# A change to a kernel

A Trainium2 kernel in raw Bass. Each change is traced through the code before it is run; then its result is given, and at the end why.

## The inputs

From the reference program:

~~~python
D_MODEL = 1024
BATCH = 1
SEQ = 128
DEPTH = 2
DEC_BATCH = 1
DEC_SEQ = 512
PAST_LEN = 128
GRID_W = 64
D_HYENA = 512
HYENA_ORDER = 2
HYENA_POS_BANDS = 16
HYENA_POS_DIM = 1 + 2 * HYENA_POS_BANDS
HYENA_FILTER_HIDDEN = 64
HYENA_WINDOW_SHIFT = 0.05
N_HEADS = 8
N_KV_HEADS = 2
HEAD_DIM = 64
ATT_Q = N_HEADS * HEAD_DIM
ATT_KV = N_KV_HEADS * HEAD_DIM
Q_BLOCK = 128
ROPE_THETA = 10000.0
D_SCONV = 512
N_BRANCH = 3
N_EXPERTS = 16
EXPERT_FF = 512
CAPACITY_FACTOR = 2
NORM_EPS = 1e-6
HY_COLS = (HYENA_ORDER + 1) * D_HYENA
ATT_COLS = ATT_Q + 2 * ATT_KV
SC_COLS = 3 * D_SCONV
GATE_COLS = N_BRANCH * D_MODEL
D_IN = HY_COLS + ATT_COLS + SC_COLS + GATE_COLS
F32 = jnp.float32
kernel_name = 'hybrid_diffusion_hyena_gqa_shortconv_ecmoe_step'
~~~

The reference program's inputs, by name, type and shape:

~~~text
x_prompt: float32 [1, 128, 1024]
x_sample: float32 [1, 512, 1024]
cache_k: float32 [1, 2, 128, 2, 64]
cache_v: float32 [1, 2, 128, 2, 64]
c: float32 [1, 1024]
c_ctx: float32 [1024]
mod_w: float32 [2, 1024, 6144]
mod_b: float32 [2, 6144]
norm1_w: float32 [2, 1024]
norm2_w: float32 [2, 1024]
w_in: float32 [2, 1024, 6912]
hy_short_w: float32 [2, 3, 1536]
hy_short_b: float32 [2, 1536]
hy_w1: float32 [2, 33, 64]
hy_b1: float32 [2, 64]
hy_w2: float32 [2, 64, 64]
hy_b2: float32 [2, 64]
hy_w3: float32 [2, 64, 2048]
hy_b3: float32 [2, 2048]
hy_decay: float32 [2, 2048]
hy_bias: float32 [2, 2, 512]
q_norm_w: float32 [2, 64]
k_norm_w: float32 [2, 64]
sc_w: float32 [2, 3, 512]
sc_b: float32 [2, 512]
w_br_a: float32 [2, 512, 1024]
w_br_b: float32 [2, 512, 1024]
w_br_c: float32 [2, 512, 1024]
w_o: float32 [2, 1024, 1024]
router_w: float32 [2, 1024, 16]
exp_w_gate: float32 [2, 16, 1024, 512]
exp_w_up: float32 [2, 16, 1024, 512]
exp_w_down: float32 [2, 16, 512, 1024]
~~~

## The kernel

This version passes the check below. Parts that the changes do not touch are left out, as marked.

~~~python
from contextlib import ExitStack
import concourse.bass as bass
import numpy as np
from concourse import mybir
ACT = mybir.ActivationFunctionType
ALU = mybir.AluOpType
AX = mybir.AxisListType
F32 = mybir.dt.float32
F32R = mybir.dt.float32r
P = 128
D = 1024
KC = D // P
DEPTH = 2
LI, LS = 128, 512
T = LI + LS
NT = T // P
GROUPS = ((0, 0, LI), (1, LI, T))
HALVES = ((0, T // 2), (T // 2, T))
FRONT, BACK, BACK_R = 56 * 256, 85 * 256 + 128, 50 * 256
DH = 512
NE = 16
EPS = 1e-6
SHIFT = 0.05
HD = 64
NQ, NKV = 8, 2
QK = (NQ + NKV) * HD
QKV = QK + NKV * HD
PAST = 128
POS = 33
FH = 64
CAP = (2 * LI // NE, 2 * LS // NE)
SLOTS = CAP[0] + CAP[1]
ITEM = 2048
SLOT = 4
N_MOD, N_FILT, N_HY, N_SC, N_QKV, N_GATE, N_BR, N_WO, N_EXP = 24, 3, 6, 6, 3, 12, 6, 4, 96
P_MOD = 1
P_DFT = P_MOD + N_MOD
# ... lines 38 to 41 left out
P_BR = P_GATE + N_GATE
P_WO = P_BR + N_BR
P_EXP = P_WO + N_WO
ITEMS = P_EXP + N_EXP
# ... lines 46 to 55 left out
def build(nc, a):
    with ExitStack() as ctx:
        def sb(name, shape):
            return ctx.enter_context(nc.sbuf_tensor(name, shape, F32))
        def sem(name):
            return ctx.enter_context(nc.semaphore(name))
        ring = sb("ring", [P, SLOT, ITEM])
        X = sb("X", [P, KC, T])
        ident = sb("ident", [P, P])
# ... lines 65 to 71 left out
        csi = sb("csi", [P, 2, P])
        cfi = sb("cfi", [P, 2, P])
# ... lines 74 to 77 left out
        cs = sb("cs", [P, KC, 32])
# ... lines 79 to 95 left out
        back = sb("back", [P, BACK])
        ps = ctx.enter_context(nc.psum_tensor("ps", [P, 8, 512], F32))
        def region(kb, shape, parts=P, r=False):
            n = int(np.prod(shape))
            o = int(kb * 256)
            if o < FRONT:
                mem, size = (front_r if r else front), FRONT
            else:
                mem, size, o = (back_r if r else back), (BACK_R if r else BACK), o - FRONT
            assert o + n <= size, (kb, shape)
            v = mem[0:parts, o:o + n]
            names = "abcd"[:len(shape)]
            if len(shape) == 1:
                return v
            return v.rearrange(f"p ({' '.join(names)}) -> p {' '.join(names)}",
                               **{names[i]: shape[i] for i in range(len(shape) - 1)})
        def region_r(kb, shape):
            return region(kb, shape, r=True)
        W2 = region_r(40, [2, 2, 1024])
        zfeat = region(88, [T], POS)
        w3 = region(91, [2048], FH + 1)
# ... lines 117 to 127 stand in the diff
        u_tm, x1_tm = region(86, [NT, DH]), region(96, [NT, DH])
        qkv = region(106, [NT, QKV])
        raw, cv = region(121, [2, T + 3]), region(126.25, [2, T + 1])
        ubuf, rstd = region(131.5, [2, T]), region(131.5, [T])
        sgb = region(136.5, [2, T])
        prep, prep2 = region(121, [2, QK]), region(126.25, [2, QK])
        qT, kT, qj = region(0, [4, T]), region(10, [P + PAST + LS]), region(13, [T])
# ... lines 135 to 144 stand in the diff
        sgin, mtmp = region(106, [4, T]), region(116, [2, T])
        h, sq2, rstd2 = region(0, [KC, T]), region(56, [KC, T]), region(131.5, [T])
        h2_hi, h2_lo = region_r(20, [NT, D]), region_r(56, [NT, D])
        Ps, Pi = region_r(40, [4, NE * HD]), region_r(76, [NE, 32])
        PTs, PTc = region_r(78, [8, LS]), region_r(94, [4, P])
        xs = region(96, [KC, NE, SLOTS])
# ... lines 151 to 160 left out
        landed = [sem(f"item_landed{s}") for s in range(SLOT)]
        item_used = sem("item_used")
        phase = sem("phase")
        cond_in, consts = sem("cond_in"), sem("consts")
        waited = sem("waited")
        lay_net, lay = sem("network_loaded"), sem("layer_vectors")
        s_cs, s_csz = sem("silu_cond"), sem("cs_zeroed")
        modrow_sb, modcol_ready, modcol_read = sem("modrow_sb"), sem("modcol_ready"), sem("modcol_read")
        f_mm, f_arg, f_sin, f_win, f_winread = sem("f_mm"), sem("f_arg"), sem("f_sin"), sem("f_win"), sem("f_winread")
# ... lines 170 to 176 stand in the diff
        OP_Y, OP_M, OP_T = KC, KC + 12, KC + 12 + KC
        OP, OP_HI = OP_T, OP_T + 2 * NT
        o_hi, o_lo = sem("outputs_hi"), sem("outputs_lo")
        w_hi, w_lo = sem("weights_hi"), sem("weights_lo")
        chunk_ready = sem("chunk_ready")
        act_freed, dve_freed = sem("act_freed"), sem("dve_freed")
        conv_done, tr_ready, tr_evac, pads = sem("conv_done"), sem("tr_ready"), sem("tr_evac"), sem("pads_zeroed")
        prep_done = sem("prep_done")
        qs_ready, qrt = sem("q_squares"), sem("q_root")
        sg_ready, sg_free = sem("sg_ready"), sem("sg_free")
        sg_stored = [sem(f"sg_stored{i}") for i in range(2)]
        cache_st = sem("cache_stored")
        a_tr, a_trev, a_ctx = sem("a_tr"), sem("a_tr_evac"), sem("ctx_loaded")
        a_qj, a_s, a_max, a_exp, a_norm, a_pt, a_ptev, a_pv, a_pvev = (sem(n) for n in (
# ... lines 191 to 196 stand in the diff
            "r_lg", "r_sub", "r_exp", "r_aff", "r_affT", "r_aft", "r_mask", "r_maskT", "r_mt", "r_pos", "r_P"))
        t_ready, t_evac, g_ready, g_evac, g_zero = (sem(n) for n in (
            "t_ready", "t_evac", "g_ready", "g_evac", "yc_zeroed"))
        e_x, e_up, e_silu, e_hid, e_t, e_hidT, e_yev, e_ycev = (sem(n) for n in (
            "e_x", "e_up", "e_silu", "e_hid", "e_t", "e_hidT", "e_yev", "e_ycev"))
        e_hlo, e_whi, e_wlo, e_used = sem("e_hidT_lo"), sem("e_weights_hi"), sem("e_weights_lo"), sem("e_quarter_used")
        c_ready, c_read = sem("c_ready"), sem("c_read")
        out_st = sem("out_stored")
        block = ctx.enter_context(nc.Block())
        def apart(eng):
            eng.sem_inc(waited, 1)
# ... lines 208 to 211 left out
        def tok(b):
            return ps[:, 2 * b:2 * b + 2, :].rearrange("p a n -> p (a n)")[:, 384:1024]
# ... lines 214 to 217 left out
        def half_item(u):
# ... lines 219 to 222 left out
            kc = 4 if P_BR <= p < P_WO else KC
# ... lines 224 to 230 left out
        def wait_half_used(eng, l, u):
# ... lines 232 to 235 left out
            else:
                eng.wait_ge(mg_ready, l * MG + 24 + u - UNITS1 - 2 * N_BR + 1)
# ... lines 238 to 244 left out
        def freed_by(c):
            def kind(x):
                return "act" if x < 12 or (x - 12) % 6 < 2 or x >= 24 else "dve"
            me = kind(c)
            return me, sum(kind(x) == me for x in range(c + 1))
        A_FREED = 12 + 4 + 9
        def wait_chunk_freed(eng, l, c):
            who, n = freed_by(c)
            if who == "act":
                eng.wait_ge(act_freed, l * A_FREED + n)
            else:
                eng.wait_ge(dve_freed, l * 8 + n)
# ... lines 257 to 269 left out
        def _(sp):
            for s in range(SLOT):
                sp.dma_start(ring[:, s, :], a["stream"][s]).then_inc(landed[s], 16)
            with sp.Fori(1, LAPS * DEPTH) as lap:
                for s in range(SLOT):
                    sp.wait_ge(item_used, lap * SLOT + (s + 1 - SLOT))
                    sp.dma_start(ring[:, s, :], a["stream"][lap * SLOT + s]).then_inc(landed[s], 16)
        @block.gpsimd
        def _(pool):
            pairs = [(tneg, "tneg"), (cfi, "cfi"), (X, "x"), (onesm, "onesm"), (ident, "ident"), (rope, "rope"),
                     (csi, "csi"), (ones1, "ones1"), (utri, "utri"), (iota, "iota")]
            for dst, name in pairs:
                pool.dma_start(dst[:], a[name]).then_inc(consts, 16)
# ... lines 283 to 294 stand in the diff
                with pool.Fori(0, 12) as g:
                    for i in range(2):
# ... lines 297 to 307 left out
                apart(pool)
                end_phase(pool, l, 1)
# ... lines 310 to 321 stand in the diff
                    if n >= 4:
                        pool.wait_ge(mg_read, l * MG + n - 3)
                        apart(pool)
                    pool.dma_start(sgin[:, n % 4, :], a["gates"][8 * br + 4 * half + m]).then_inc(sg_in[n % 4], 16)
                for i in range(4, PHASES):
                    if i == 7:
                        pool.memset(yc, 0.0).then_inc(g_zero, 1)
                        with pool.Fori(0, NE // 4) as b:
                            for ee in range(4):
                                pool.wait_ge(item_used, l * ITEMS + b * 24 + (P_EXP + 6 * ee - 8))
# ... lines 332 to 338 left out
        def _(pe):
            def item(l, p, j=0):
                pe.wait_ge(landed[p % SLOT], l * (16 * LAPS) + j * 16 + 16 * (p // SLOT + 1))
                return ring[:, p % SLOT, :]
# ... lines 343 to 353 left out
            def half_ready(l, u):
                pe.wait_ge(w_lo, l * UNITS + u + 1)
                if u % 2:
                    pe.sem_inc(item_used, 1)
            def mean_square(l, src, n):
                for k in range(KC):
                    pe.wait_ge(s_sq, l * 16 + 8 * n + k + 1)
                    for c0, c1 in HALVES:
                        mm = pe.matmul(tokh(0)[:, c0:c1], onesm[:], src[:, k, c0:c1], start=k == 0, stop=k == KC - 1)
                mm.then_inc(s_ms, 1)
            for _ in range(4):
                pe.drain().then_inc(e_used, 1)
            pe.wait_ge(cond_in, 32)
            pe.wait_ge(s_cs, 1)
            for _ in range(2):
                pe.drain().then_inc(a_pv, 1)
            with pe.Fori(0, DEPTH) as l:
                def modulation(it):
                    def turn(s):
                        pe.wait_ge(modrow_sb, l * N_MOD + 4 * it + s + 5)
                        pe.wait_ge(modcol_read, l * N_MOD + 4 * it + s + 3)
                        for c in range(2):
                            mm = pe.matmul(ps[:, 2 + s % 2, 2 * c:2 * c + 2], mrow[:, s, P * c:P * c + P], sel[:],
# ... lines 377 to 389 left out
                def network(n):
                    apart(pe)
                    w, src = ((fw[0:POS, 0:FH], zfeat), (fw[:, FH:2 * FH], fh1))[n]
# ... lines 393 to 412 left out
                for t in range(NT):
                    taps(2 * t)
                    taps(2 * t + 1)
                    if t < 4:
# ... lines 417 to 435 stand in the diff
                def h_part(part, k):
                    return (h_hi, h_lo)[part][:, k, :]
                def transposes(c):
                    pe.wait_ge(conv_done, l * 12 + c + 1)
# ... lines 440 to 448 stand in the diff
                    if c >= 3:
                        wait_chunk_freed(pe, l, c - 3)
# ... lines 451 to 543 left out
                with pe.Fori(1, 3) as j:
                    heads(j, False, False)
                heads(3, False, True)
                for kt in range(NT):
                    values(3, 1, kt)
# ... lines 549 to 592 stand in the diff
                    if n % 2 == 0:
                        half_ready(l, UNITS1 + n // 2)
# ... lines 595 to 643 left out
                for n in range(3 * KC):
# ... lines 645 to 647 left out
                    bank = ps[:, n % 4, :]
# ... lines 649 to 728 left out
                for m in range(KC):
# ... lines 730 to 732 left out
                    tb = tok(m % 4)
# ... lines 734 to 745 left out
        def _(act):
            def copy(o, i):
                return act.activation(o, i, ACT.Copy)
            def split(l, u):
                p, src = half_item(u)
# ... lines 751 to 753 left out
            def split_first(l, u):
                p, src = half_item(u)
                act.wait_ge(landed[p % SLOT], l * (16 * LAPS) + 16 * (p // SLOT + 1))
                copy(half_dst(u, 0), src).then_inc(w_hi, 1)
            def norm(l, n, squares, root, dst):
# ... lines 759 to 765 left out
                for k in range(KC):
                    act.wait_ge(s_xn, l * 16 + 8 * n + k + 1)
                    for g, c0, c1 in GROUPS:
                        x = dst[:, k, c0:c1] if n else h_x[:, k, c0:c1]
                        ins = act.activation(dst[:, k, c0:c1], x, ACT.Identity, bias=mod[:, 24 * n + k, g:g + 1])
                    ins.then_inc(s_h if n else x_hi, 1)
# ... lines 772 to 775 left out
            act.activation(cs[:, :, 0:2], cond[:], ACT.Silu).then_inc(s_cs, 1)
# ... lines 777 to 779 left out
            act.drain().then_inc(e_ycev, 1)
            for _ in range(2):
                act.drain().then_inc(a_exp, 1)
            act.drain().then_inc(a_ptev, 1)
            act.drain().then_inc(a_pvev, 1)
            with act.Fori(0, DEPTH) as l:
                for dst, src in ((fw[:], a["fw"][l]), (zfeat, a["zfeat"])):
                    act.dma_start(dst, src).then_inc(lay_net, 16)
                for dst, src in ((vec[:], a["vec"][l]), (dec, a["decay"][l]), (fbias, a["fbias"][l]),
                                 (rw[:], a["router"][l]), (qkw[:], a["qkw"][l])):
                    act.dma_start(dst, src).then_inc(lay, 16)
                act.wait_ge(landed[0], l * (16 * LAPS) + 16)
                copy(w3, ring[0:FH + 1, 0, :]).then_inc(item_used, 1)
                def modulation(it):
                    for s in range(4):
                        act.wait_ge(item_used, l * ITEMS + P_MOD + 4 * it + s + 1)
                        act.wait_ge(modcol_read, l * N_MOD + 4 * it + s + 1)
                        copy(mrow[:, s, :], ps[:, s % 2, 0:256]).then_inc(modrow_sb, 1)
                def sine(n, dst):
                    act.wait_ge(f_arg, l * 2 + n + 1)
                    act.activation(dst[0:FH, :], farg, ACT.Sin).then_inc(f_sin, 1)
# ... lines 801 to 806 left out
                for t in range(NT):
                    if t:
                        act.wait_ge(f_tapsread, l * 10 + 2 * t)
# ... lines 810 to 823 stand in the diff
                def evac_tr(c):
                    act.wait_ge(tr_ready, l * 8 + c + 1)
                    dst = (u_tm, x1_tm)[c // 4][:, :, P * (c % 4):P * (c % 4) + P]
                    src = ps[:, 6:8, :].rearrange("p a n -> p (a n)")[:, 0:T].rearrange("p (t n) -> p t n", t=NT)
                    copy(dst, src).then_inc(tr_evac, 1)
# ... lines 829 to 859 left out
                def turn(it, last):
                    for n in range(8):
# ... lines 862 to 864 left out
                        p, src = half_item(32 + n)
# ... lines 866 to 878 left out
                def exp(j, u):
# ... lines 880 to 882 left out
                    src = ps[:, 2 * (u % 2):2 * (u % 2) + 2, :].rearrange("p a n -> p (a n)")[:, 0:n]
# ... lines 884 to 911 left out
                with act.Fori(1, 3) as j:
                    heads(j, False, False)
# ... lines 914 to 919 stand in the diff
                    copy(m_hi[c // 4][:, c % 4, :], merged[:, c, :]).then_inc(x_hi, 1)
                for br in range(3):
                    if br < 2:
                        split_first(l, UNITS1 + br)
                    for k in range(4):
                        copy(Y_hi[:, br, k, :], Y3[:, br, k, :]).then_inc(x_hi, 1)
# ... lines 926 to 952 left out
                with act.Fori(0, NE // 4) as b:
                    for ee in range(4):
# ... lines 955 to 963 left out
                        def quarter_hi(v):
                            p, src = quarter_item(ee, v)
# ... lines 966 to 988 left out
        def _(dve):
            settle = dve.drain
            def split(l, u):
                src = half_item(u)[1]
                dve.wait_ge(w_hi, l * UNITS + u + 1)
                dve.tensor_tensor(half_dst(u, 1), src, half_dst(u, 0).bitcast(F32), ALU.subtract).then_inc(w_lo, 1)
            def norm(l, n, root, dst):
                def lo(k):
                    dve.wait_ge(x_hi, l * OP_HI + k + 1)
                    for g, c0, c1 in GROUPS:
                        ins = dve.scalar_tensor_tensor(out=h_lo[:, k, c0:c1], in0=h_x[:, k, c0:c1],
# ... lines 1000 to 1006 left out
                for k in range(KC):
                    for g, c0, c1 in GROUPS:
                        ins = dve.scalar_tensor_tensor(out=dst[:, k, c0:c1], in0=X[:, k, c0:c1],
# ... lines 1010 to 1016 left out
            def residual(src, k, gate):
                for g, c0, c1 in GROUPS:
                    ins = dve.scalar_tensor_tensor(out=X[:, k, c0:c1], in0=src[:, c0:c1],
                                                   scalar=mod[:, gate + k, g:g + 1], in1=X[:, k, c0:c1],
                                                   op0=ALU.mult, op1=ALU.add)
                return ins
            dve.memset(cs[:], 0.0)
            dve.memset(eps[:], EPS)
            settle().then_inc(s_csz, 1)
            for _ in range(SLOT):
                settle().then_inc(modcol_read, 1)
            settle().then_inc(e_yev, 1)
            with dve.Fori(0, DEPTH) as l:
                dve.wait_ge(lay_net, l * 32 + 32)
                dve.wait_ge(lay, l * 80 + 80)
                dve.memset(fh2[FH:FH + 1, :], 1.0).then_inc(f_ones, 1)
                dve.tensor_scalar(win, dec, -1.0, None, ALU.mult)
                settle()
                dve.tensor_tensor(dec, dec, win, ALU.max).then_inc(f_dec, 1)
                def modulation(it):
                    for s in range(4):
                        dve.wait_ge(modcol_ready, l * N_MOD + 4 * it + s + 1)
                        n = 8 * it + 2 * s
                        dve.tensor_tensor(mod[:, n:n + 2, :],
                                          ps[:, 2 + s % 2, 0:4].rearrange("p (c g) -> p c g", c=2),
                                          vec[:, n:n + 2].unsqueeze(2).to_broadcast([P, 2, 2]),
                                          ALU.add).then_inc(modcol_read, 1)
# ... lines 1044 to 1056 left out
                def taps(n):
# ... lines 1058 to 1070 left out
                    ins = dve.tensor_tensor(fb[:, t, o, :], fdir[:, 1, :], fdir[:, 0, :], ALU.subtract)
                    if t <= 1:
                        settle()
                        ins = dve.tensor_tensor(fa[0:1, t, o, :], fa[0:1, t, o, :], fbias[:, o, :], ALU.add)
                    ins.then_inc(f_tapsread, 1)
# ... lines 1076 to 1080 left out
                for t in range(NT):
                    taps(2 * t)
                    taps(2 * t + 1)
# ... lines 1084 to 1089 stand in the diff
                                             .to_broadcast([P, KC, 2]),
                                             op0=ALU.add, op1=ALU.mult)
                end_phase(dve, l, 0)
                dve.wait_ge(consts, N_CONSTS)
                for b in range(2):
                    for c0 in (0, LI + 1, T + 2):
                        ins = dve.memset(raw[:, b, c0:c0 + 1], 0.0)
                ins.then_inc(pads, 1)
# ... lines 1098 to 1100 left out
                def conv(dst, src, w, bias):
                    dve.tensor_scalar(dst, src(1), vec[:, w + 1:w + 2], vec[:, bias:bias + 1], ALU.mult, ALU.add)
                    for tap in (0, 2):
                        settle()
                        ins = dve.scalar_tensor_tensor(out=dst, in0=src(tap), scalar=vec[:, w + tap:w + tap + 1],
                                                       in1=dst, op0=ALU.mult, op1=ALU.add)
                    return ins
                for c in range(24):
# ... lines 1109 to 1111 left out
                    if c < 12:
# ... lines 1113 to 1116 left out
                        ins = conv(cv[:, b, :], lambda i: raw[:, b, i:i + T + 1], V_HYW + 3 * c, V_HYB + c)
# ... lines 1118 to 1130 left out
                    if (c - 12) % 6 < 4:
                        dve.wait_ge(act_freed, l * A_FREED + freed_by(12 + 6 * ((c - 12) // 6) + b)[1])
                        for c0, c1, x in pieces:
                            ins = dve.tensor_tensor(raw[:, b, 1 + c0 + x:1 + c1 + x], tokh(c % 3)[:, c0:c1],
# ... lines 1135 to 1138 left out
                    else:
                        for c0, c1, x in pieces:
                            ins = dve.tensor_tensor(Y3[:, 2, j, c0:c1], tokh(c % 3)[:, c0:c1],
# ... lines 1142 to 1195 left out
                def row_max(j, u):
# ... lines 1197 to 1199 left out
                    src = ps[:, 2 * (u % 2):2 * (u % 2) + 2, :].rearrange("p a n -> p (a n)")[:, 0:n]
# ... lines 1201 to 1226 left out
                with dve.Fori(0, 3) as j:
                    heads(j, False)
                heads(3, True)
                end_phase(dve, l, 2)
# ... lines 1231 to 1254 stand in the diff
                        dve.wait_ge(x_hi, l * OP_HI + OP_Y + 4 * br + k + 1)
                        dve.tensor_tensor(Y_lo[:, br, k, :], Y3[:, br, k, :], Y_hi[:, br, k, :].bitcast(F32),
                                          ALU.subtract).then_inc(x_lo, 1)
                def merged_lo(c):
                    dve.wait_ge(x_hi, l * OP_HI + OP_M + c + 1)
                    dve.tensor_tensor(m_lo[:, c, :], merged[:, c, :], m_hi[c // 4][:, c % 4, :].bitcast(F32),
                                      ALU.subtract).then_inc(x_lo, 1)
# ... lines 1262 to 1264 left out
                for n in range(24):
# ... lines 1266 to 1269 left out
                    dst = mtmp[:, n % 2, :] if br else merged[:, c, :]
                    ins = dve.tensor_tensor(dst, tokh(n % 4), sgin[:, n % 4, :], ALU.mult)
                    if br:
                        settle()
                        ins = dve.tensor_tensor(merged[:, c, :], merged[:, c, :], dst, ALU.add)
# ... lines 1275 to 1299 left out
                def token_lo(n):
                    dve.wait_ge(x_hi, l * OP_HI + OP_T + n + 1)
                    cols = slice(512 * (n % 2), 512 * (n % 2) + 512)
# ... lines 1303 to 1350 left out
                with dve.Fori(0, NE // 4) as b:
                    for ee in range(4):
                        p0 = P_EXP + 6 * ee
                        def hidden(hf):
                            dve.wait_ge(e_silu, l * 2 * NE + b * 8 + (2 * ee + hf + 1))
                            dve.wait_ge(item_used, l * ITEMS + b * 24 + (p0 + 2 * hf + 2))
                            cols = slice(256 * hf, 256 * hf + 256)
# ... lines 1358 to 1385 left out
                def outputs_lo(m):
                    cols = slice(P * m, P * m + P)
# ... lines 1388 to 1392 left out
                for m in range(KC):
# ... lines 1394 to 1396 left out
                    residual(tok(m % 4), m, 40).then_inc(c_read, 1)
                end_phase(dve, l, 8)
CONSTS = ("ident", "onesm", "ones1", "utri", "sel", "zfeat", "tneg", "rope", "iota", "csi", "cfi", "cs")
def constants():
    f = np.float32
    out = {"ident": np.eye(P), "onesm": np.full((P, P), 1 / D), "ones1": np.ones((P, P)),
           "utri": np.triu(np.ones((P, P)), 1), "iota": np.tile(np.arange(1, HD + 1), (P, 1))}
    sel = np.zeros((P, 2))
    for g in range(2):
# ... lines 1406 to 1418 stand in the diff
    ar, ac = (n // 64)[:, None] * inv, (n % 64)[:, None] * inv
    cosv = np.concatenate([np.cos(ar), np.cos(ar), np.cos(ac), np.cos(ac)], 1)
    sinv = np.concatenate([-np.sin(ar), np.sin(ar), -np.sin(ac), np.sin(ac)], 1)
    out["rope"] = np.stack([x.reshape(4, P, HD).transpose(1, 0, 2) for x in (cosv, sinv)], 1)
    def tables(L):
        k = np.arange(L) + 0.5
        th, ph = np.pi * np.outer(k, k) / L, np.pi * np.outer(np.arange(L), k) / L
# ... lines 1426 to 1433 stand in the diff
    def columns(dst, m, width, kc):
        for i in range(m.shape[1] // width):
            dst[i] = m[:, i * width:(i + 1) * width].reshape(kc, P, width).transpose(1, 0, 2).reshape(P, -1)
    heads = np.concatenate([np.concatenate([np.arange(HD) + HD * j, np.arange(HD) + HD * (4 + j)])
# ... lines 1438 to 1464 left out
def kernel(**inputs):
# ... lines 1466 to 1495 left out
    args = {k: nc.dram_tensor(f"in_{k}", v.shape, F32, kind="ExternalInput").ap() for k, v in arrays.items()}
    args["kspec"] = nc.dram_tensor("kspec", [2, NT, 2, P, DH], F32, kind="Internal").ap()
    args["gates"] = nc.dram_tensor("gates", [24, P, T], F32, kind="Internal").ap()
    for name, shape in (("y", [P, KC, T]), ("new_k", [DEPTH, SEQ_C, P]), ("new_v", [DEPTH, SEQ_C, P])):
        args[name] = nc.dram_tensor(f"out_{name}", shape, F32, kind="ExternalOutput").ap()
# ... lines 1501 to 1505 left out
~~~

## The check

Each version is built for the chip and then run in the instruction-level simulator with its race detector on. The run must end, and the outputs must be finite and agree with the reference within bounds. A version can fail by a data race, a semaphore race, a deadlock, NaN or inf, wrong values, a read of memory that it has not written, or a refusal by the build. The simulator fills memory that was never written with NaN and refuses most reads of bytes that still belong to an earlier tile. The race detector takes semaphore waits and drains, with what follows from them, as order. Queue order serves between TensorE's matmuls and transposes, except in the row-tile case below; on another engine it does not order a compute instruction's write after an earlier compute instruction's read, whatever the distance. It also counts as data races, when nothing orders them, two engines on one PSUM bank and 32-partition quadrant, reads included; two matmuls from different row tiles of one tiling mode into one bank and quadrant; and two Pool instructions in which different Q7 cores both read or both write the same 16 partitions, the cores being counted from each operand's start partition. A wait on an engine's compute instruction covers its earlier compute instructions. Most reads of SBUF or PSUM bytes last written under another tensor's name are refused, padding included.

## Change 1, to the kernel above

~~~diff
--- before.py
+++ after.py
@@ -117,11 +117,12 @@
         fa, fb = region(0, [NT, 2, DH]), region(20, [NT, 2, DH])
         win, dec = region(40, [2048]), region(48, [2048])
         fdir = region(56, [2, DH])
-        kout = region(60, [4, DH])
+        kout = region(60, [2, 2, DH])
+        kodd = region(81, [2, DH])
         farg, frnd = region(68, [T], FH), region(70.5, [T], FH)
         fh1, fh2 = region(73, [T], FH), region(75.5, [T], FH + 1)
         fbias = region(78, [2, DH], 1)
-        mrow = region(82, [4, 256])
+        mrow = region(85, [4, 256])
         h_hi, h_lo, h_x = region_r(0, [KC, T]), region_r(20, [KC, T]), region(20, [KC, T])
         Y3 = region(56, [3, 4, T])
         sq = region(56, [KC, T])
@@ -135,10 +136,11 @@
         ctxv = region(15.5, [P])
         PT, PTi = region(16, [2, NT, LS]), region(36, [2, P])
         Pb = region(37, [2, T])
-        Kb = region(0, [NT, 2, DH])
-        Yb = region(20, [NT, 2, DH])
-        CS = region(40, [2, 4, DH])
-        ytmp = region(106, [4, DH])
+        Kp, Kb = region(0, [2, DH]), region(4, [2, 2, 2, DH])
+        Yp, Yb = region(20, [2, DH]), region(24, [2, 2, 2, DH])
+        CSF, CSB = region(40, [2, 4, 256]), region(48, [2, 2, DH])
+        yodd = region(106, [2, 2, DH])
+        ysum, ymul = region(114, [2, 2, DH]), region(122, [4, 2, DH])
         Y_hi, Y_lo = region_r(0, [3, 4, T]), region_r(56, [3, 4, T])
         merged, m_lo = region(86, [KC, T]), region_r(86, [KC, T])
         m_hi = [region_r(30, [4, T]), region_r(0, [4, T])]
@@ -170,7 +172,8 @@
         f_ones, f_dec = sem("f_ones"), sem("f_dec")
         f_taps, f_tapsread = sem("f_taps"), sem("f_taps_read")
         k_ready, k_evac = sem("k_ready"), sem("k_evac")
-        k_stored = [sem(f"k_stored{i}") for i in range(4)]
+        k_odd = sem("k_odd_copied")
+        k_stored = [sem(f"k_stored{i}") for i in range(2)]
         s_sq, s_ms, s_rt, s_rstd, s_xn, s_h = (sem(n) for n in (
             "squares", "mean_square", "root", "rstd_ready", "x_normed", "h_ready"))
         x_hi, x_lo = sem("operand_hi"), sem("operand_lo")
@@ -191,6 +194,7 @@
             "a_qj", "a_scores", "a_max", "a_exp", "a_norm", "a_pt", "a_ptev", "a_pv", "a_pvev"))
         cs_loaded, k_loaded, k_free = sem("cs_loaded"), sem("k_loaded"), sem("k_free")
         y_fwd, y_mul, y_inv, y_out = sem("y_fwd"), sem("y_mul"), sem("y_inv"), sem("y_out")
+        y_odd, y_sum = sem("y_odd_copied"), sem("y_summed")
         sg_in = [sem(f"sg_in{i}") for i in range(4)]
         mg_ready, mg_read, MG = sem("merge_ready"), sem("merge_read"), 24 + KC
         r_lg, r_sub, r_exp, r_aff, r_affT, r_aft, r_mask, r_maskT, r_mt, r_pos, r_P = (sem(n) for n in (
@@ -283,12 +287,13 @@
             for i in range(2):
                 pool.drain().then_inc(sg_free, 1)
             with pool.Fori(0, DEPTH) as l:
-                for n in range(20):
-                    pool.wait_ge(k_evac, l * 20 + n + 1)
+                for n in range(10):
+                    o, u = n // 5, n % 5
+                    pool.wait_ge(k_evac, l * 10 + n + 1)
                     apart(pool)
-                    pool.dma_start(a["kspec"][n // 10, (n % 10) // 2, n % 2],
-                                   kout[:, n % 4, :]).then_inc(k_stored[n % 4], 16)
-                for i in range(4):
+                    dst = a["kspec"][o, 1 + 2 * ((u - 1) // 2):3 + 2 * ((u - 1) // 2), (u - 1) % 2] if u else a["kspec"][o, 0]
+                    pool.dma_start(dst.rearrange("i p n -> p i n"), kout[:, n % 2]).then_inc(k_stored[n % 2], 16)
+                for i in range(2):
                     pool.wait_ge(k_stored[i], l * 80 + 80)
                     apart(pool)
                 end_phase(pool, l, 0)
@@ -310,12 +315,13 @@
                 pool.dma_start(kT[:, P:P + PAST], a["ctx_k"][l]).then_inc(a_ctx, 16)
                 pool.dma_start(ctxv, a["ctx_v"][l]).then_inc(a_ctx, 16)
                 end_phase(pool, l, 2)
-                pool.dma_start(CS, a["cs"]).then_inc(cs_loaded, 16)
+                pool.dma_start(region(40, [4096]), a["cs"]).then_inc(cs_loaded, 16)
                 for o in range(2):
                     if o:
-                        pool.wait_ge(y_mul, l * 10 + 5)
+                        pool.wait_ge(y_mul, l * 6 + 3)
                         apart(pool)
-                    pool.dma_start(Kb, a["kspec"][o].rearrange("c r p n -> p c r n")).then_inc(k_loaded, 16)
+                    pool.dma_start(region(0, [NT, 2, DH]),
+                                   a["kspec"][o].rearrange("c r p n -> p c r n")).then_inc(k_loaded, 16)
                 end_phase(pool, l, 3)
                 for n in range(24):
                     half, br, m = n // 12, n % 12 // 4, n % 4
@@ -417,19 +423,23 @@
                         modulation(2 + t)
                 pe.wait_ge(modrow_sb, l * N_MOD + N_MOD + 4)
                 pe.wait_ge(consts, N_CONSTS)
-                cf = [item(l, P_DFT + r).rearrange("p (t k) -> p t k", t=4) for r in range(2)]
+                cf = [item(l, P_DFT + r)[:, 0:1024].rearrange("p (t k) -> p t k", t=4) for r in range(2)]
                 pe.wait_ge(f_tapsread, l * 10 + 10)
-                for n in range(20):
-                    o, kc, r = n // 10, n % 10 // 2, n % 2
-                    src = (fa, fb)[r]
+                for n in range(10):
+                    o, u = n // 5, n % 5
+                    b = 2 * (n % 2)
                     if n >= 2:
-                        pe.wait_ge(k_evac, l * 20 + n - 1)
-                    if kc == 0:
-                        mm = pe.matmul(ps[:, n % 2, :], cfi[:, r, :], src[:, 0, o, :], start=True, stop=True)
-                    for t in range(4 if kc else 0):
-                        mm = pe.matmul(ps[:, n % 2, :], cf[r][:, t, P * (kc - 1):P * kc], src[:, 1 + t, o, :],
-                                       start=t == 0, stop=t == 3)
-                    mm.then_inc(item_used if n >= 18 else k_ready, 1)
+                        pe.wait_ge(k_evac, l * 10 + n - 1)
+                    if u == 0:
+                        for r in range(2):
+                            mm = pe.matmul(ps[:, b + r, :], cfi[:, r, :], (fa, fb)[r][:, 0, o, :], start=True, stop=True)
+                    else:
+                        kt, r = (u - 1) // 2, (u - 1) % 2
+                        for odd in (1, 0):
+                            for t in range(2):
+                                mm = pe.matmul(ps[:, b + odd, :], cf[r][:, 2 * odd + t, P * kt:P * kt + P],
+                                               (fa, fb)[r][:, 1 + 2 * odd + t, o, :], start=t == 0, stop=t == 1)
+                    mm.then_inc(item_used if n >= 8 else k_ready, 1)
                 end_phase(pe, l, 0)
                 mean_square(l, sq, 0)
                 pe.wait_ge(s_rt, l * 2 + 1)
@@ -440,9 +450,9 @@
                     if c:
                         pe.wait_ge(tr_evac, l * 8 + c)
                     for t in range(NT):
-                        x0 = P * t + (t > 0)
-                        mm = pe.transpose(ps[:, 6 + t // 4, P * (t % 4):P * (t % 4) + P], cv[:, c % 2, x0:x0 + P],
-                                          ident[:])
+                        x0 = LI + 1 + 256 * ((t - 1) % 2) + (t - 1) // 2
+                        cols = slice(x0, x0 + 255, 2) if t else slice(0, P)
+                        mm = pe.transpose(ps[:, 6 + t // 4, P * (t % 4):P * (t % 4) + P], cv[:, c % 2, cols], ident[:])
                     mm.then_inc(tr_ready, 1)
                 for c in range(24):
                     half_ready(l, c)
@@ -549,44 +559,53 @@
                 end_phase(pe, l, 2)
                 pe.wait_ge(cs_loaded, l * 16 + 16)
                 for o in range(2):
+                    def forward(kt):
+                        for odd in range(2):
+                            if o and kt == 0:
+                                pe.wait_ge(y_out, l * 5 + 2 + 2 * odd)
+                            for r in range(2):
+                                for t in range(2):
+                                    mm = pe.matmul(ps[:, 4 * kt + 2 * odd + r, :], CSF[:, r, 2 * odd + t, P * kt:P * kt + P],
+                                                   u_tm[:, 1 + 2 * odd + t, :], start=t == 0, stop=t == 1)
+                        mm.then_inc(y_fwd, 1)
+                    def inverse(kt):
+                        pe.wait_ge(y_mul, l * 6 + 3 * o + kt + 1)
+                        for m in range(4):
+                            for odd in range(2):
+                                if not o and odd != m // 2:
+                                    continue
+                                for r in range(2):
+                                    first, last = kt + r == 0, kt + r == 2
+                                    if o == 0:
+                                        mm = pe.matmul(ps[:, m, :], CSB[:, kt, r, P * m:P * m + P], Yb[:, kt, odd, r, :],
+                                                       start=first, stop=last)
+                                    else:
+                                        mm = pe.matmul(ps[:, m, 256 * odd:256 * odd + 256],
+                                                       Yb[:, kt, odd, r, P * m:P * m + P],
+                                                       CSB[:, kt, r, 256 * odd:256 * odd + 256],
+                                                       start=first and odd == 0, stop=last and odd == 1)
+                            if kt:
+                                mm.then_inc(y_inv, 1)
+                    forward(0)
+                    forward(1)
+                    pe.wait_ge(y_sum, l * 4 + 2 * o + 2)
                     if o:
-                        pe.wait_ge(y_out, l * 9 + 5)
-                    for kc in range(NT):
-                        n = 5 * o + kc
-                        if kc >= 4:
-                            pe.wait_ge(y_mul, l * 10 + n - 3)
+                        pe.wait_ge(y_out, l * 5 + 5)
+                    for r in range(2):
+                        mm = pe.matmul(ps[:, 4 + r, :], csi[:, r, :], u_tm[:, 0, :], start=True, stop=True)
+                    mm.then_inc(y_fwd, 1)
+                    inverse(0)
+                    inverse(1)
+                    pe.wait_ge(y_mul, l * 6 + 3 * o + 3)
+                    if o == 0:
                         for r in range(2):
-                            bank = 2 * (kc % 4) + r
-                            if kc == 0:
-                                mm = pe.matmul(ps[:, bank, :], csi[:, r, :], u_tm[:, 0, :], start=True, stop=True)
-                            for t in range(4 if kc else 0):
-                                mm = pe.matmul(ps[:, bank, :], CS[:, r, t, P * (kc - 1):P * kc], u_tm[:, 1 + t, :],
-                                               start=t == 0, stop=t == 3)
-                        mm.then_inc(y_fwd, 1)
-                    pe.wait_ge(y_mul, l * 10 + 5 * o + 5)
-                    for m in range(NT - o):
-                        n = 5 * o + m
-                        if m >= 2:
-                            pe.wait_ge(y_out, l * 9 + n - 1)
-                        b = 2 * (m % 2)
-                        if o == 0 and m == 0:
+                            mm = pe.matmul(ps[:, 6, :], csi[:, r, :], Yp[:, r, :], start=r == 0, stop=r == 1)
+                    else:
+                        for m in range(4):
                             for r in range(2):
-                                mm = pe.matmul(ps[:, b, :], csi[:, r, :], Yb[:, 0, r, :], start=r == 0, stop=r == 1)
-                        elif o == 0:
-                            for kc in range(4):
-                                for r in range(2):
-                                    mm = pe.matmul(ps[:, b, :], CS[:, r, kc, P * (m - 1):P * m], Yb[:, 1 + kc, r, :],
-                                                   start=kc + r == 0, stop=kc + r == 4)
-                        else:
-                            tb = tok(m % 2)
-                            for r in range(2):
-                                pe.matmul(tb[:, 0:LI], Yb[:, 0, r, P * m:P * m + P], csi[:, r, :], start=r == 0,
-                                          stop=r == 1)
-                            for kc in range(4):
-                                for r in range(2):
-                                    mm = pe.matmul(tb[:, LI:T], Yb[:, 1 + kc, r, P * m:P * m + P], CS[:, r, kc, :],
-                                                   start=kc + r == 0, stop=kc + r == 4)
-                        mm.then_inc(y_inv, 1)
+                                mm = pe.matmul(ps[:, 6, P * m:P * m + P], Yp[:, r, P * m:P * m + P], csi[:, r, :],
+                                               start=r == 0, stop=r == 1)
+                    mm.then_inc(y_inv, 1)
                 end_phase(pe, l, 3)
                 for n in range(24):
                     half, br, m = n // 12, n % 12 // 4, n % 4
@@ -810,14 +829,20 @@
                     act.activation(win, dec, ACT.Exp, scale=tneg[:, t:t + 1]).then_inc(f_win, 1)
                     if t < 4:
                         modulation(2 + t)
-                for n in range(20):
-                    if n >= 18:
-                        act.wait_ge(item_used, l * ITEMS + P_DFT + n - 17)
+                for n in range(10):
+                    if n >= 8:
+                        act.wait_ge(item_used, l * ITEMS + P_DFT + n - 7)
                     else:
-                        act.wait_ge(k_ready, l * 18 + n + 1)
-                    if n >= 4:
-                        act.wait_ge(k_stored[n % 4], l * 80 + 16 * (n // 4))
-                    copy(kout[:, n % 4, :], ps[:, n % 2, :]).then_inc(k_evac, 1)
+                        act.wait_ge(k_ready, l * 8 + n + 1)
+                    b = 2 * (n % 2)
+                    if n % 5:
+                        if n >= 2:
+                            act.wait_ge(k_evac, l * 10 + n - 1)
+                        copy(kodd[:, n % 2, :], ps[:, b + 1, :]).then_inc(k_odd, 1)
+                    else:
+                        if n >= 2:
+                            act.wait_ge(k_stored[n % 2], l * 80 + 16 * (n // 2))
+                        copy(kout[:, n % 2], ps[:, b:b + 2, :]).then_inc(k_evac, 1)
                 end_phase(act, l, 0)
                 norm(l, 0, sq, rstd, h_hi)
                 act.wait_ge(pads, l + 1)
@@ -914,6 +939,12 @@
                 heads(3, False, True)
                 evac_values(3)
                 end_phase(act, l, 2)
+                for n in range(4):
+                    o, kt = n // 2, n % 2
+                    act.wait_ge(y_fwd, l * 6 + 3 * o + kt + 1)
+                    if o:
+                        act.wait_ge(y_sum, l * 4 + n - 1)
+                    copy(yodd[:, kt], ps[:, 4 * kt + 2:4 * kt + 4, :]).then_inc(y_odd, 1)
                 end_phase(act, l, 3)
                 def merged_hi(c):
                     act.wait_ge(mg_read, l * MG + (21 + c - 4 if c >= 4 else 9 + c))
@@ -1084,6 +1115,21 @@
                     if t < 4:
                         modulation(2 + t)
                 settle()
+                for n in range(10):
+                    if n % 5 == 0:
+                        continue
+                    r = (n % 5 - 1) % 2
+                    dve.wait_ge(k_odd, l * 8 + n - n // 5)
+                    if n >= 2:
+                        dve.wait_ge(k_stored[n % 2], l * 80 + 16 * (n // 2))
+                    even, odd = ps[:, 2 * (n % 2), :], kodd[:, n % 2, :]
+                    dve.tensor_tensor(kout[:, n % 2, 0, :], even, odd, ALU.add)
+                    if r == 0:
+                        ins = dve.tensor_tensor(kout[:, n % 2, 1, :], even, odd, ALU.subtract)
+                    else:
+                        ins = dve.tensor_tensor(kout[:, n % 2, 1, :], odd, even, ALU.subtract)
+                    ins.then_inc(k_evac, 1)
+                settle()
                 for n in range(2):
                     dve.scalar_tensor_tensor(out=ws[:, n], in0=mod[:, 24 * n + 8:24 * n + 16, :], scalar=1.0,
                                              in1=vec[:, V_N1 + 8 * n:V_N1 + 8 * n + 8].unsqueeze(2)
@@ -1231,24 +1277,47 @@
                 for o in range(2):
                     dve.wait_ge(k_loaded, l * 32 + 16 * o + 16)
                     apart(dve)
-                    for kc in range(NT):
+                    for kt in range(2):
                         settle()
-                        dve.wait_ge(y_fwd, l * 10 + 5 * o + kc + 1)
-                        uc, us = ps[:, 2 * (kc % 4), :], ps[:, 2 * (kc % 4) + 1, :]
-                        kr, ki = Kb[:, kc, 0, :], Kb[:, kc, 1, :]
-                        for i, (x, y) in enumerate(((uc, kr), (us, ki), (us, kr), (uc, ki))):
-                            dve.tensor_tensor(ytmp[:, i, :], x, y, ALU.mult)
+                        dve.wait_ge(y_odd, l * 4 + 2 * o + kt + 1)
+                        even = ps[:, 4 * kt:4 * kt + 2, :]
+                        dve.tensor_tensor(ysum[:, 0], even, yodd[:, kt], ALU.add)
+                        dve.tensor_tensor(ysum[:, 1], even, yodd[:, kt], ALU.subtract).then_inc(y_sum, 1)
                         settle()
-                        dve.tensor_tensor(Yb[:, kc, 0, :], ytmp[:, 0, :], ytmp[:, 1, :], ALU.add)
-                        dve.tensor_tensor(Yb[:, kc, 1, :], ytmp[:, 2, :], ytmp[:, 3, :],
-                                          ALU.subtract).then_inc(y_mul, 1)
-                    for m in range(NT - o):
-                        dve.wait_ge(y_inv, l * 9 + 5 * o + m + 1)
+                        for i in range(2):
+                            for j in range(2):
+                                dve.tensor_tensor(ymul[:, 2 * i + j], ysum[:, i],
+                                                  Kb[:, kt, i, j].unsqueeze(1).to_broadcast([P, 2, DH]), ALU.mult)
+                        settle()
+                        dve.tensor_tensor(ysum[:, 0, 0], ymul[:, 0, 0], ymul[:, 1, 1], ALU.add)
+                        dve.tensor_tensor(ysum[:, 0, 1], ymul[:, 0, 1], ymul[:, 1, 0], ALU.subtract)
+                        dve.tensor_tensor(ysum[:, 1, 0], ymul[:, 2, 0], ymul[:, 3, 1], ALU.subtract)
+                        dve.tensor_tensor(ysum[:, 1, 1], ymul[:, 2, 1], ymul[:, 3, 0], ALU.add)
+                        settle()
+                        dve.tensor_tensor(Yb[:, kt, 0], ysum[:, 0], ysum[:, 1], ALU.add)
+                        dve.tensor_tensor(Yb[:, kt, 1], ysum[:, 0], ysum[:, 1], ALU.subtract).then_inc(y_mul, 1)
+                    settle()
+                    dve.wait_ge(y_fwd, l * 6 + 3 * o + 3)
+                    for i in range(2):
+                        dve.tensor_tensor(ymul[:, i], ps[:, 4:6, :], Kp[:, i].unsqueeze(1).to_broadcast([P, 2, DH]), ALU.mult)
+                    settle()
+                    dve.tensor_tensor(Yp[:, 0], ymul[:, 0, 0], ymul[:, 1, 1], ALU.add)
+                    dve.tensor_tensor(Yp[:, 1], ymul[:, 0, 1], ymul[:, 1, 0], ALU.subtract).then_inc(y_mul, 1)
+                    for m in range(4):
+                        dve.wait_ge(y_inv, l * 10 + 5 * o + m + 1)
                         if o == 0:
-                            ins = dve.tensor_tensor(u_tm[:, m, :], ps[:, 2 * (m % 2), :], x1_tm[:, m, :], ALU.mult)
+                            ins = dve.tensor_tensor(u_tm[:, 1 + m, :], ps[:, m, :], x1_tm[:, 1 + m, :], ALU.mult)
                         else:
-                            ins = dve.tensor_tensor(Y3[:, 0, m, :], tok(m % 2), Y3[:, 0, m, :], ALU.mult)
-                        ins.then_inc(y_out, 1)
+                            gate = Y3[:, 0, m, LI:T].rearrange("p (i q) -> p q i", q=2)
+                            ins = dve.tensor_tensor(gate, ps[:, m, :].rearrange("p (q i) -> p q i", q=2), gate, ALU.mult)
+                        if o == 0:
+                            ins.then_inc(y_out, 1)
+                    dve.wait_ge(y_inv, l * 10 + 5 * o + 5)
+                    if o == 0:
+                        dve.tensor_tensor(u_tm[:, 0, :], ps[:, 6, :], x1_tm[:, 0, :], ALU.mult).then_inc(y_out, 1)
+                    else:
+                        gate = Y3[:, 0, :, 0:LI]
+                        dve.tensor_tensor(gate, ps[:, 6, :].rearrange("p (m i) -> p m i", m=4), gate, ALU.mult)
                 end_phase(dve, l, 3)
                 def branch_lo(br):
                     for k in range(4):
@@ -1406,13 +1475,14 @@
         sel[g::32, g] = 1
     out["sel"] = sel
     z, tn = np.zeros((POS, T)), np.zeros((P, NT))
+    halves = np.concatenate([np.arange(0, LS, 2), np.arange(1, LS, 2)])
     for (g, c0, c1), L in zip(GROUPS, (LI, LS)):
-        n = np.arange(L)
+        n = halves if g else np.arange(L)
         bands = np.linspace(1e-4, 15, 16)
         ang = 2 * np.pi * n[:, None] * bands[None] / L
         z[:, c0:c1] = np.concatenate([(n / (L - 1))[:, None], np.cos(ang), np.sin(ang)], 1).T
         for t in range(c0 // P, c1 // P):
-            tn[:, t] = -(np.arange(P) + P * t - c0) / (L - 1)
+            tn[:, t] = -n[P * t - c0:P * t - c0 + P] / (L - 1)
     out["zfeat"], out["tneg"] = z, tn
     n = np.arange(LS)
     inv = 10000.0 ** (-np.arange(0, 32, 2) / 32)
@@ -1426,8 +1496,12 @@
         return np.stack([np.cos(th), np.sin(th)]), np.stack([np.cos(ph), np.sin(ph)]) / L
     (ci, fi), (cl, fl) = tables(LI), tables(LS)
     out["csi"], out["cfi"] = ci.transpose(1, 0, 2), fi.transpose(1, 0, 2)
-    out["cs"] = cl.reshape(2, 4, P, LS).transpose(2, 0, 1, 3)
-    out["cf"] = fl.reshape(2, 4, P, LS).transpose(0, 2, 1, 3).reshape(2, P, ITEM)
+    cl, fl = cl[:, halves, 0:256], fl[:, halves, 0:256]
+    forward = cl.reshape(2, 4, P, 256).transpose(2, 0, 1, 3).reshape(P, -1)
+    back = cl.reshape(2, LS, 2, P).transpose(3, 2, 0, 1).reshape(P, -1)
+    out["cs"] = np.concatenate([forward, back], 1)
+    out["cf"] = np.zeros((2, P, ITEM))
+    out["cf"][:, :, 0:1024] = fl.reshape(2, 4, P, 256).transpose(0, 2, 1, 3).reshape(2, P, 1024)
     return {k: np.ascontiguousarray(v, dtype=f) for k, v in out.items()}
 def weight_stream(w, cf):
     out = np.zeros((DEPTH, ITEMS, P, ITEM), np.float32)
~~~

### Trace

1. Hunks in order.
 - Regions, front: `kout` [2,2,DH] at 60, new `kodd` at 81, `mrow` moved to 85.
 - Regions, spectral phase: `Kp/Kb`, `Yp/Yb`, `CSF/CSB`, `yodd`, `ysum`, `ymul`.
 - Semaphores: `k_odd`, `k_stored` cut to 2, `y_odd`, `y_sum`.
 - Pool: 10 stores of `kout[:, n % 2]`, waits on `k_evac` at l*10+n+1; table load through a flat view, spectrum load through `region(0, [NT, 2, DH])`.
 - PE: ten filter units on banks 0 to 3; transposes with step 2; `forward` and `inverse` on banks 0 to 7.
 - ACT: ten evacuation turns, feeding `k_evac` or `k_odd`; four `yodd` copies.
 - DVE: eight combining turns feeding `k_evac`; new spectral products; gate products.
 - Constants: even positions then odd positions, half-width tables.

2. Front regions, in units of 256 floats. `kout` has 2048 floats: 60 to 68, ending where `farg` starts. `kodd` has 1024: 81 to 85. `fbias` covers 78 to 82 on one partition, so unit 81 is shared. Its reader is `taps`; PE passes `pe.wait_ge(f_tapsread, l * 10 + 10)` before the first filter unit, and ACT writes `kodd` after `k_ready`. That sharing closes.
 `mrow` covers 85 to 89, while `zfeat` covers 88 to 90.5. Slot 3 of `mrow` therefore lies on `zfeat[:, 0:256]`. Can the copy precede network 0's read? If ACT runs `sine(0, ...)` first, the wait on `f_arg` would put the read earlier. The calls of `modulation(0)` and the networks stand in left-out lines, so this remains open.

3. Spectral regions. `Kp` 0 to 4, `Kb` 4 to 20, `Yp` 20 to 24, `Yb` 24 to 40, `CSF` 40 to 48, `CSB` 48 to 56. `yodd` has 2048 floats, 106 to 114; `ysum` 114 to 122; `ymul` 122 to 138. Each starts where its neighbour ends. The flat load of 4096 floats fills 40 to 56, matching forward 2*4*256 = 2048 and back 2*2*512 = 2048. `Kb[kt,i,r]` is spectrum block 1+2*kt+i, matching the store slice `1 + 2*((u-1)//2)` and its following block. The layouts agree.

4. Filter units, first trips. n=0: PE banks 0 and 1; ACT copies both and increments `k_evac` to 1. n=1: PE banks 2 and 3; ACT copies bank 3 to `kodd[1]` and raises `k_odd` to 1. DVE waits for `n - n // 5` = 1, reads bank 2, and raises `k_evac` to 2. DVE's wait on `k_odd` also covers ACT's earlier copy for n=0, so increments 1 and 2 are ordered. n=2: PE waits `k_evac` at 1, ACT does too. ACT reads bank 1 while DVE later reads bank 0; these are different banks.

5. The handover from DVE to ACT at n=4, 5. Counts of `k_evac` are relative to l*10. Which increment is the fifth?
 - n=4: ACT waits `k_evac` at 3, copies bank 1, raises `k_odd` to 4. DVE waits `k_odd` at 4 and `k_stored[0]` at 32, combines, and should raise `k_evac` to 5.
 - n=5: PE waits `pe.wait_ge(k_evac, l * 10 + n - 1)`, which is 4, satisfied by units 0 to 3. It raises `k_ready` to 6.
 - ACT at n=5 takes the else branch: `k_ready` at 6 and `act.wait_ge(k_stored[n % 2], l * 80 + 16 * (n // 2))`, which is 32 on slot 1, the stores of n=1 and n=3. Store 3 required `k_evac` at 4. There is no wait on `k_evac` in this branch.
 Thus neither PE's input chain, the store chain nor ACT's own queue contains DVE's n=4 instruction. ACT's `.then_inc(k_evac, 1)` for n=5 and DVE's for n=4 are unordered.

6. Who waits for 5? Pool's store of n=4 waits `k_evac` at 5, as do PE and ACT for n=6. ACT's n=5 increment can satisfy these before DVE has written `kout[:, 0]` or finished reading bank 0. Pool could store unfinished data, and PE n=6 could overwrite banks 0 and 1. Does Pool's own ordering repair this? Pool issues store 4 after store 3's issue only, and `apart` comes after the wait. The question stays unanswered by any ordering edge: one wait can be met by different increments, from two engines.

7. Later filter trips. n=6: DVE waits `k_odd` at 5, and ACT's copy comes after its n=5 copy, so the pair 5, 6 is ordered. The stores per slot total 5, or 80 counts, matching the final waits. `k_ready` has 8 increments per layer and the last two go to `item_used`, matching ACT. The counts close; the ordering at n=5 does not.

8. Transposes. For t=1, x0 = 129, slice 129 to 384 step 2 has 128 columns. For t=3, x0 = 385, last selected column 639. For t=4, x0 = 386 and last 640, inside T+1 = 641. For t=2, x0 = 130 is wrong? `(t-1)%2` = 1 gives 385 for t=2, and `(t-1)//2` = 1 gives 130 for t=3.

9. Correction to step 8: starts for t=1 to 4 are 129, 385, 130, 386. This is even positions in two halves, then odd positions in two halves, the order of `halves`. The access closes.

10. Spectral phase, bank 6. At o=0 the short sequence's inverse writes `ps[:, 6, :]` and raises `y_inv` to 5; DVE reads bank 6 and raises `y_out` to 5. At o=1, `forward(0)` waits `y_out` at 2 and then 4. `forward(1)` writes banks 4 to 7 with no `y_out` wait, since the condition is `if o and kt == 0`. The wait at 5 comes after both calls. Does any other edge include DVE's read of bank 6? `y_out` 4 comes from the preceding DVE product, not the fifth. PE's overwrite of bank 6 is therefore unordered with that DVE read. The Trainium skill's PSUM page calls for semaphore guarding by bank and quadrant; here all four quadrants are shared. This is a second fault, a data race.

11. Remaining spectral counts. `y_fwd` receives 3 per o, `y_mul` 3 per o, `y_inv` 5 per o; the waits use 6, 6 and 10 per layer. The yodd reuse is guarded by `y_sum` at n-1. The broadcasts read SBUF and at most one operand is PSUM. At o=1, `inverse` puts two column groups in one bank. Its `start=first and odd == 0` clears bits at the first matmul; odd=1 then overwrites its clear columns, as the Trainium skill's PSUM page states. This closes.

12. Ranking: the `k_evac` ambiguity is met in phase 0 of layer 0 and exists regardless of durations, because no edge joins the two increments. The bank 6 overlap follows in phase 3. The `mrow`/`zfeat` overlap would come earlier, but its order is not printed. The forecast is a semaphore race on `k_evac`, with a data race as the alternative.

Verdict before the run: it fails with a semaphore race (chance of passing: 5 in 100).

### Result

The version failed with a semaphore race.

~~~text
SemaphoreRace: Activation (I-6425) increments semaphore 126:k_evac from 5 to 6 and is not ordered after Pool (I-145)'s wait for it >= 5, which can be met by DVE (I-8213) (incremented it to 5) and also by this update: on hardware the wait may pass after either.
~~~

## Trying a fix

Step 5 found it: DVE's `k_evac` increment to 5 is unit 4, Activation's 5 to 6 is unit 5, and Pool's wait for 5 is store 4 in step 6. Activation must wait for 5 first. Step 10's bank 6 lacks a wait on `y_out` 5; mended too.

~~~diff
--- before.py
+++ after.py
@@ -562,6 +562,6 @@
                     def forward(kt):
                         for odd in range(2):
-                            if o and kt == 0:
-                                pe.wait_ge(y_out, l * 5 + 2 + 2 * odd)
+                            if o and kt <= odd:
+                                pe.wait_ge(y_out, l * 5 + 2 + 2 * odd + kt)
                             for r in range(2):
                                 for t in range(2):
@@ -842,4 +842,5 @@
                     else:
                         if n >= 2:
+                            act.wait_ge(k_evac, l * 10 + n)
                             act.wait_ge(k_stored[n % 2], l * 80 + 16 * (n // 2))
                         copy(kout[:, n % 2], ps[:, b:b + 2, :]).then_inc(k_evac, 1)
~~~

Activation's increment to 6 now follows the increments that Pool's wait counts. Unit 4 on DVE needs no later Activation work, so no deadlock arises. In `forward`, the waits become 2, 4 and, for `forward(1)` on banks 6 and 7, 5; DVE's fifth increment needs only `y_inv` already issued. No count or space changes. The `mrow` and `zfeat` overlap, whose order is not printed, remains the main risk. Chance of passing: 82 in 100.

The patched version passed the check.

The pass confirms that the two edits together satisfy the checker; the patched version was not run on a chip. The `k_evac` wait cures the reported fault and gives up ACT's unit 5 copy running beside DVE's unit 4. No run tested the `y_out` hunk alone, so bank 6 stays an argument from the code. That hunk makes PE's later wait on `y_out` 5 redundant.

## Why change 1 failed

The message reports a breach of this rule: an increment that a wait does not count must be ordered after that wait, or after the increments that it counts. Before the change ACT alone raised `k_evac`, so one engine's order gave that. On a chip the results could be wrong (not run), because engines are ordered only by semaphores: Pool could store an unfinished `kout[:, 0]`, and PE could overwrite bank 0 while DVE reads it.

The trace in hindsight. Step 5 decided it by listing what ACT's n = 5 waits for, and step 6 named the wait in the message.

Step 8 is false: "For t=3, x0 = 385" should be 130, with last column 384; 385 belongs to t=2. Step 9 corrects it.

Step 10's second fault stands on the code, though no run shows it. The patched version waits for the fifth `y_out` before `forward(1)` writes bank 6.

Step 2 left `mrow` over `zfeat` open because the deciding lines are left out. The patch leaves both regions where they were, so the pass settles that order for the checker.

To carry over. When a change splits the increments of one semaphore between two engines, check at each switch of producer, for each wait that counts only up to the earlier increment, that the later increment is ordered, directly or through other waits, after the earlier one or after that wait. A consumer's count does not say which engine supplied it.
